# A change to a kernel

A Trainium2 kernel in raw Bass. Each change is traced through the code before it is run; then its result is given, and at the end why.

## The inputs

From the reference program:

~~~python
D_MODEL = 1024
BATCH = 1
SEQ = 512
DEPTH = 2
GRID_W = 64
CTX_LEN = 256
EPS = 1e-6
N_MOD = 6
ATTN_HEADS = 8
ATTN_KV_HEADS = 2
HEAD_DIM = 64
AXIS_DIM = HEAD_DIM // 2
ROPE_THETA = 10000.0
Q_BLOCK = 128
SSM_HEADS = 8
SSM_HEAD_DIM = 64
SSM_D_INNER = SSM_HEADS * SSM_HEAD_DIM
SSM_GROUPS = 2
SSM_STATE = 64
SSM_CONV_W = 3
SSM_CHUNK = 128
SSM_CONV_DIM = SSM_D_INNER + 2 * SSM_GROUPS * SSM_STATE
Q_DIM = ATTN_HEADS * HEAD_DIM
KV_DIM = ATTN_KV_HEADS * HEAD_DIM
IDX_K = Q_DIM
IDX_V = IDX_K + KV_DIM
IDX_Z = IDX_V + KV_DIM
IDX_XBC = IDX_Z + SSM_D_INNER
IDX_DT = IDX_XBC + SSM_CONV_DIM
IN_PROJ_DIM = IDX_DT + 2 * SSM_HEADS
MIX_OUT_DIM = Q_DIM + SSM_D_INNER
SC_CONV_W = 3
FFN_HIDDEN = -(-(8 * D_MODEL) // (3 * 256)) * 256
N_EVEN = (DEPTH + 1) // 2
N_ODD = DEPTH // 2
DEPTH_2 = 1
RWKV_HEADS = 16
RWKV_DIM = RWKV_HEADS * HEAD_DIM
DECAY_LORA = 64
AAA_LORA = 64
GATE_LORA = 160
GN_EPS = HEAD_DIM * 1e-5
DIL_GROUPS = ((128, 1), (512, 4), (2048, 16))
def setup_inputs(seed=0):
    out = dict(first_inputs(seed))
    for name, value in second_inputs(seed + 1).items():
        if name != "x":
            out[name + "_2"] = value
    return out
def setup_inputs(seed=0):
    import zlib
    import numpy as np
    out = dict(_drawn_inputs(seed))
    spreads = {}
    factors = {'ctx': 3.714,
     'hy_q_norm': 8.0,
     'hy_k_norm': 8.0,
     'hy_conv_b': 6.76,
     'hy_d_skip': 7.593,
     'hy_ssm_norm': 3.781,
     'norm_mix_g_2': 4.506,
     'w2_2': 3.586,
     'a0_2': 4.531,
     'k_k_2': 28.87,
     'k_a_2': 3.186,
     'gn_w_2': 39.382,
     'gn_b_2': 42.418,
     'norm_x_g_2': 8.0,
     'norm_mem_g_2': 8.0,
     'norm_ffn_g_2': 15.73,
     'norm_final_g_2': 7.531}
    for name, (base, spread) in spreads.items():
        noise = np.random.default_rng([zlib.crc32(name.encode()), seed]).standard_normal(out[name].shape)
        drawn = base * np.exp(spread * noise) if base else spread * noise
        out[name] = jnp.asarray(drawn.astype(out[name].dtype))
    for name, factor in factors.items():
        out[name] = (out[name] * factor).astype(out[name].dtype)
    return out
~~~

## The kernel

This version passes the check below. Parts that the changes do not touch are left out, as marked.

~~~python
from contextlib import ExitStack
import concourse.bass as bass
import numpy as np
from concourse import mybir
F32 = mybir.dt.float32
F32R = mybir.dt.float32r
ALU = mybir.AluOpType
ACT = mybir.ActivationFunctionType
AXX = mybir.AxisListType.X
AXXY = mybir.AxisListType.XY
ds = bass.ds
P = 128
D = 1024
# ... lines 14 to 17 left out
NT, NC, NA = T // P, TC // P, TA // P
BANK = 512
EPS = 1e-6
HEAD = 64
NPAIR = 4
GRID_W = 64
# ... lines 24 to 32 left out
CHUNK = 64
# ... lines 34 to 71 left out
def const_tables():
# ... lines 73 to 75 left out
    same = (s // HEAD) == (t // HEAD)
# ... lines 77 to 87 left out
    rows = np.repeat(np.arange(T // GRID_W), GRID_W).astype(f)
    cols = np.tile(np.arange(GRID_W), T // GRID_W).astype(f)
# ... lines 90 to 94 left out
    strict, incl = (sc < tc).astype(f), (sc <= tc).astype(f)
# ... lines 96 to 116 left out
    def __init__(self, sem, steps, loop=False):
        self.sem, self.steps, self.n = sem, steps.split(), len(steps.split())
        self.credit, self.at = self.n if loop else 0, 0
    def done(self, step, i=0):
        return i * self.n + (self.credit + self.steps.index(step) + 1)
# ... lines 122 to 124 left out
    def step(self, name):
        assert self.steps[self.at % self.n] == name, (name, self.steps[self.at % self.n])
        self.at += 1
        return 1
# ... lines 129 to 133 left out
        per, within = [0] * SLOTS, []
# ... lines 135 to 144 left out
        _, land, per, within, n = self.stages[name]
# ... lines 146 to 214 left out
def two_blocks(nc, a, consts_d, bias_d, out):
    ctx = ExitStack()
    with ctx:
        def sb(name, n, parts=P):
            return ctx.enter_context(nc.sbuf_tensor(name, [parts, n], F32))
        def sem(name):
            return ctx.enter_context(nc.semaphore(name))
# ... lines 222 to 230 left out
        def part(name, byte, at, *shape):
# ... lines 232 to 237 left out
        PS = ctx.enter_context(nc.psum_tensor("PS", [P, 8, BANK], F32))
        bank = [PS[:, b, :] for b in range(8)]
        def banks(b, n):
            return PS[:, b:b + n, :].rearrange("p b n -> p (b n)")
        CONST = sb("CONST", sum(CONSTS.values()))
        const, _at = {}, 0
        for _name, _n in CONSTS.items():
# ... lines 245 to 304 left out
        def row(name, src, r0=0, c0=0):
# ... lines 306 to 351 left out
        ring.plan("rw", RW_PAIRS - 1, [1, 1, 1, 4])
# ... lines 353 to 364 left out
        in_pe = prog("in_pe", "lead " + " ".join(f"t{m}" for m in range(12)) + " cols")
        in_act = prog("in_act", "lead silu_c silu_cc " + " ".join(f"e{m}" for m in range(12)) + " cols")
        in_dve = prog("in_dve", "eps")
        ada_zero = prog("ada_zero", "first")
        ada_ctx, ada_pe = prog("ada_ctx", "s0 s1 s2 s3", loop=True), prog("ada_pe", "first")
        blocks_pe, blocks_dve = (prog(f"blocks_{e}", " ".join(f"b{b}" for b in range(len(ADA_BLOCKS)))) for e in ("pe", "dve"))
        ada_dve = prog("ada_dve", "mod gain modc gainc")
        norm_lat, norm_ctx = NormStage(prog, "norm_lat", True), NormStage(prog, "norm_ctx", True)
        hy_act = prog("hy_act", "q0 sq0 q1 sq1 root0 k ksq root1 q2 sq2 kroot q3 sq3 root2 z0 root3")
# ... lines 374 to 377 left out
        by_step = lambda names: " ".join(names(g) for g in range(STEPS))
# ... lines 379 to 384 left out
        cv_dve = prog("cv_dve", " ".join(f"a{j} b{j} c{j}" for j in range(XBC_TILES)))
        cv_act = prog("cv_act", " ".join(f"s{j}" for j in range(XBC_TILES)))
        dt_dve = prog("dt_dve", "skip neg abs u d r ru corr pos sp dt dta acs tot wdt")
        dt_act = prog("dt_act", "aexp e l dte dcy")
        ss_pe = prog("ss_pe", " ".join(f"tx{c}" for c in range(NA)) + " tb0 tb1 cb0 cb1 acs tot")
# ... lines 390 to 395 left out
        xw_dve = prog("xw_dve", " ".join(f"x{d}{i}" for i in range(NPAIR) for d in range(2)))
        sl_dve = prog("sl_dve", "xdt0 xdt1 m0 ce0 df2 m1 ce1 df3 "
                      "f_c0 b_c1 f_0 b_3 f_1 b_2 f_2 b_1 f_3 b_0 m2 ce2 ce3 m3 h0 h1 y gy", loop=True)
        ada2_dve = prog("ada2_dve", "g1 g2 g3")
# ... lines 400 to 404 left out
        shifted_parts = "z0 " + " ".join(f"z{k + 1} l{k}" for k in range(KD - 1)) + f" l{KD - 1}"
        all_high = "".join(f" hi{k}" for k in range(KD))
# ... lines 407 to 413 left out
        sl2_dve = prog("sl2_dve", " ".join(f"w{f} v{f} a{f} b{f} c{f} y{f} x{f} l{f}" for f in range(4)), loop=True)
        one_act, one_pe = prog("one_act", " ".join(f"sq{k}" for k in range(KD)) + " root"), prog("one_pe", "ssq")
        one_dve, one_pool = prog("one_dve", "f sq eps rstd"), prog("one_pool", " ".join([f"a{k}" for k in range(1, KD - 1)] + [f"x{k}" for k in range(KD)]))
        both_act = prog("both_act", "scale")
        LEVELS = (2, 4, 8, 16, 32)
        levels = range(len(LEVELS))
        norm_mix2 = ScaleStage(prog, "norm_mix2", "rstd " + " ".join(f"n{k}" for k in range(KD)))
        rl_act = prog("rl_act", "tanh ad gd0 gd1")
        rl_dve = prog("rl_dve", "zero raw0 d0 m0 raw1 d1 m1 raw2 d2 m2")
        front = "cs t km bb rt at0 at bt kt"
        rf_pe, rf_act = prog("rf_pe", "lora kss"), prog("rf_act", "raw0 raw1 raw2 sw aa ksq kroot e1 en")
        rf_dve = prog("rf_dve", f"d1 m1 kkr d0 m0 d2 m2 nmax ninv nk {front} rk")
        rw_steps, rz_steps = {}, {}
        for steps, ahead in ((rw_steps, True), (rz_steps, False)):
            def next_pair(names):
# ... lines 429 to 438 stand in the diff
                            + " ".join(f"z{l}0 z{l}1"
                                       + (next_pair("d1 m1 kkr") if l == 0 else next_pair("d0 m0") if l == 1 else "") for l in levels)
                            + next_pair("nmax ninv nk") + "bv gt0 gt1 dh st1 rq s1 s2 s3 s4 s5 s6" + next_pair("d2 m2") + "ys yc"
                            + next_pair(front) + "grs yn yb out" + next_pair("rk"))
            steps["pool"] = " ".join(f"m{l}0 m{l}1" for l in levels)
        rw_pe, rw_act, rw_dve, rw_pool = (prog(f"rw_{e}", rw_steps[e], loop=True) for e in ("pe", "act", "dve", "pool"))
        rz_pe, rz_act, rz_dve, rz_pool = (prog(f"rz_{e}", rz_steps[e]) for e in ("pe", "act", "dve", "pool"))
        dbias_in = [sem(f"dbias_in{e}") for e in range(2)]
        dw_in, dw_used = [sem(f"dw_in{b}") for b in range(2)], [sem(f"dw_used{b}") for b in range(2)]
        dil_steps = lambda names: " ".join(names(n) for n in range(DIL_STEPS))
        dil_turns = lambda n: " ".join(f"t{n}{g}" for g in range(NG))
# ... lines 450 to 456 left out
        mp_act, mp_dve = (prog(f"mp_{e}", " ".join([f"y{k}" for k in range(KD)] + ["a0", "a1"] + [f"x{k}" for k in range(KD)])) for e in ("act", "dve"))
        mg_act = prog("mg_act", "r a hi", loop=True)
        mg_dve = prog("mg_dve", "r a sum lo", loop=True)
        norm_x2 = ScaleStage(prog, "norm_x2", " ".join(f"l{k}" for k in range(KD)) + " rstd")
        xa_steps = lambda names: " ".join(names(n) for n in range(XA_STEPS))
        ended_head = lambda n: f" o{n // 4 - 1}" if n and n % 4 == 0 else ""
        filled = lambda n, names: "".join(" " + names(*XA_UNITS[u]) for u in XA_FILL.get(n, ()) if names(*XA_UNITS[u]))
        outputs = lambda n, name: "".join(f" {name}{o}" for o in XA_OUT.get(n, ()))
# ... lines 465 to 467 left out
        xa_dve = prog("xa_dve", " ".join(f"{kind}0{j}" for kind in "qk" for j in range(XH)) + " max0 "
                      + xa_steps(lambda n: (f"max{n + 1} " if n + 1 < XA_STEPS else "") + f"inv{n} p{n}" + ended_head(n)
                                 + filled(n, lambda half, kind, j: f"{kind}{half}{j}" if kind != "v" else "") + outputs(n, "c")) + " o3")
        xa_pe = prog("xa_pe", "s0 s1 " + xa_steps(lambda n: (f"s{n + 2}" if n + 2 < XA_STEPS else "") + (f" pv{n // 4 - 1}" if n and n % 4 == 0 else "")
                                                  + "".join(f" c{o}" for o in XA_OUT.get(n, ()) if o % 2 == 0) + f" t{n}") + " pv3 d0 d1 d2 d3")
        norm_ffn2 = ScaleStage(prog, "norm_ffn2", " ".join(f"l{k}" for k in range(KD)) + " rstd")
        ff2_act = prog("ff2_act", " ".join(f"h{f} hi{f}" for f in range(KD)), loop=True)
        ff2_dve = prog("ff2_dve", " ".join(f"r{f} l{f}" for f in range(KD)) + " " + " ".join(f"d{o}" for o in range(KD)), loop=True)
# ... lines 476 to 482 left out
        XNH, XNL = part("XNH", arena_at, 0, KD, T), part("XNL", hxf_at, 0, KD, T)
        HH, HL = part("HH", arena_at, KD * T, FT, T), part("HL", arena_at, (KD + FT) * T, FT, T)
        WH, WL = part("WH", arena_at, (KD + 2 * FT) * T, 2, D), part("WL", arena_at, (KD + 2 * FT) * T + 2 * D, 2, D)
# ... lines 486 to 494 left out
        AR = t_rw(NT, 2, P)
# ... lines 496 to 498 left out
        BKT = t_rw(2, T)
        TOK = t_rw(NT, 5, P)
        GR = t_rw(8, 4, CHUNK)
        XZ, PM, MT = t_rw(2, 2, NT, CHUNK), t_rw(8, CHUNK), t_rw(8, CHUNK)
# ... lines 503 to 513 left out
        YRL, YAL = part("YRL", arena_at, 0, KD, T), part("YAL", arena_at, KD * T, 2, T)
        YAH, YRH = part("YAH", arena_at, (KD + 2) * T, 2, T), part("YRH", arena_at, (KD + 4) * T, KD, T)
        XN2H = part("XN2H", arena_at, (2 * KD + 4) * T, KD, T)
        MGH, MGL = part("MGH", arena_at, (3 * KD + 4) * T, KD, T), part("MGL", arena_at, (4 * KD + 4) * T, KD, T)
# ... lines 518 to 521 left out
        MNH, MNL = part("MNH", arena_at, (5 * KD + 4) * T, KD, TC), part("MNL", arena_at, MN_AT, KD, TC)
        OXH, OXL = part("OXH", arena_at, 0, KD, T), part("OXL", arena_at, KD * T, KD, T)
# ... lines 524 to 530 left out
        def chunk_pairs(b):
            return PS[:, b:b + 2, 0:NT * HEAD].rearrange("p c (t d) -> p t c d", d=HEAD)
# ... lines 533 to 540 left out
        def norm_act(act, st, src, sq, tokens, b, dst=None, gain=None, shift=None, ready=None, weight=None, eps=0):
# ... lines 542 to 554 left out
        def norm_act_out(act, st, dst=None, gain=None, shift=None):
# ... lines 556 to 583 left out
        def scaled_act(act, st, src, dst, gain, sq, ready, weight=None, ks=range(KD)):
# ... lines 585 to 627 left out
        def norm_dve(dve, st, src, dst, tokens, gain=None):
# ... lines 629 to 643 left out
        def tiles(slot, n=KD, width=P):
# ... lines 645 to 650 left out
        def unit_product(pe, name, u, i, dst, rhs, kts, start=True, stop=True, width=P, ready=None):
# ... lines 652 to 657 left out
        def split_product(pe, name, u, i, dst, hi, lo, kts, start=True, stop=True, ready=None):
# ... lines 659 to 668 left out
        def split_pair(pe, name, i, dst, st, hi, lo, apart=4):
# ... lines 670 to 695 left out
        def _(sp):
# ... lines 697 to 718 left out
            def ada_unit(n):
# ... lines 720 to 723 left out
                rows = a["ada_w"][layer].rearrange("(k p) n -> k p n", p=P)[k, :, block * D:(block + 1) * D]
                nc.sync.dma_start(AW[:, u, :], rows).then_inc(aw_in[u], 16)
# ... lines 726 to 757 left out
            for layer in range(2):
                if layer:
                    with sp.Fori(0, 2) as i:
                        for u in range(12):
                            part = (1, 2, 0)[u % 3]
                            s = ring.slot("sc_in", u)
                            sp.wait_ge(freed[s], ring.free("sc_in", u, i))
                            nc.sync.dma_start(tiles(s), w_cols(a["sc_w_in"][0], (i * 4 + (u // 3 + part * KD)) * P)).then_inc(landed[s], 16)
# ... lines 766 to 845 left out
            with sp.Fori(0, 2) as i:
                for u in range(4):
                    s = ring.slot("xa_out", u)
                    rows = a["xa_wo_2"][0].rearrange("(q k p) n -> q p k n", q=2, p=P)[ds(i, 1), :, :, 2 * u * P:2 * (u + 1) * P]
                    sp.wait_ge(freed[s], ring.free("xa_out", u, i))
                    nc.sync.dma_start(tiles(s, XH, 2 * P), rows.rearrange("q p k n -> (q p) k n")).then_inc(landed[s], 16)
# ... lines 852 to 867 left out
        def _(pool):
            start_credit(pool, "pool")
            nc.gpsimd.memset(ROWS[:, 1:NROWG, :], 0.0).then_inc(rows_clear, 1)
            nc.gpsimd.memset(ADA0, 0.0).then_inc(ada_zero.sem, ada_zero.step("first"))
# ... lines 872 to 879 left out
            for part in range(2):
                for g in range(2):
                    nc.gpsimd.dma_start(BC0[0:HEAD, part, g, :], XS[g * HEAD:(g + 1) * HEAD, 4 + part, :]).then_inc(bc_in, 16)
# ... lines 883 to 906 left out
            def level_masks(i, at, p_pe, p_dve, p_pool):
                for l in levels:
                    for e in range(2):
                        if l == 0:
                            pool.wait_ge(p_dve.sem, p_dve.done(f"g{2 + e}", at))
                            pool.wait_ge(rw_pe.sem, rw_pe.before(f"p{len(LEVELS) - 1}{e}", i))
                        else:
                            pool.wait_ge(p_pe.sem, p_pe.done(f"p{l - 1}{e}", at))
                        nc.gpsimd.tensor_tensor(MT[:, 4 * e:4 * e + 4, :], GR[:, 4 * e:4 * e + 4, 0, :],
                                                             mid(const[f"level{LEVELS[l]}"], NT), ALU.mult).then_inc(p_pool.sem, p_pool.step(f"m{l}{e}"))
# ... lines 917 to 931 left out
        def _(pe):
# ... lines 933 to 952 left out
            mm.then_inc(in_pe.sem, in_pe.step("cols"))
            norm_pe(pe, norm_lat, XN_SQ, T, 6)
            norm_pe(pe, norm_ctx, CX_SQ, TC, 5)
            pe.wait_ge(in_act.sem, in_act.done("cols"))
# ... lines 957 to 961 left out
            mm.then_inc(ada_pe.sem, ada_pe.step("first"))
# ... lines 963 to 997 left out
            pe.wait_ge(hy_act.sem, hy_act.done("ksq"))
# ... lines 999 to 1015 left out
            def scores(g):
# ... lines 1017 to 1019 left out
                halves = [slice(e * HEAD, (e + 1) * HEAD) for e in range(2)]
# ... lines 1021 to 1128 left out
            for i in range(NPAIR):
# ... lines 1130 to 1168 left out
                def inside(q):
                    d, e = divmod(q, 2)
                    h = slice(e * HEAD, (e + 1) * HEAD)
                    for c in range(NT):
                        nc.tensor.matmul(bank[5][h, c * P:(c + 1) * P], XDT[:, d, c, h], MSSD[:, q, c, :], start=(d == 0 and c == 0), stop=False)
                def border(q):
                    d, e = divmod(q, 2)
                    h = slice(e * HEAD, (e + 1) * HEAD)
                    for c in range(NT):
                        t = slice(c * P, (c + 1) * P)
# ... lines 1179 to 1205 left out
            def group_out(o, g):
# ... lines 1207 to 1211 left out
                elif g:
# ... lines 1213 to 1232 left out
            def feed_forward(layer):
                scaled_pe(pe, norm_ffn[layer], SQ_MIX2, 6)
                up, down = f"gate_up{layer}", f"down{layer}"
                with pe.Fori(0, FT // 2) as i:
                    for u in range(4):
# ... lines 1238 to 1241 left out
                        elif u > 1:
# ... lines 1243 to 1254 left out
            with pe.Fori(0, 2) as i:
                for u in range(12):
# ... lines 1257 to 1264 left out
                    elif u > 1:
# ... lines 1266 to 1274 left out
            for u, n in enumerate((P, P, GATE_LORA - P)):
# ... lines 1276 to 1284 left out
            halves = [slice(0, HEAD), slice(HEAD, P)]
            items = [(e, t) for e in range(2) for t in range(NT)]
            def decay_products(name, i, p_pe):
                s = ring.slot(name, 3)
                pe.wait_ge(landed[s], ring.arrived(name, 3, i))
                for h, b in zip(halves, (3, 4)):
# ... lines 1291 to 1302 left out
            pe.wait_ge(rf_act.sem, rf_act.done("ksq"))
# ... lines 1304 to 1311 left out
            def pair_pass(i, at, p_pe, p_act, p_dve, p_pool, ahead):
                if ahead:
                    early = lambda ks: projection(2, ks, "raw1")
# ... lines 1315 to 1318 left out
                def projection(u, ks, read):
                    s = ring.slot("rw", u)
                    if ks[0] == 0:
                        bank_read(read)
                        pe.wait_ge(landed[s], ring.arrived("rw", u, i))
# ... lines 1324 to 1341 left out
                if ahead:
# ... lines 1343 to 1347 left out
                    pe.wait_ge(one_act.sem, one_act.done("root"))
                pe.wait_ge(rw_dve.sem, rw_dve.before("kt", i))
                pe.wait_ge(rw_act.sem, rw_act.before("groot", i))
                for t in range(NT):
                    cols = slice(t * P, (t + 1) * P)
                    for n, src in enumerate((AR[:, t, 0, :], BKT[:, 0, cols], BKT[:, 1, cols], PRKV[:, 2, cols])):
                        mm = nc.tensor.transpose(bank[t][:, n * P:(n + 1) * P], src, IDENT)
                    mm.then_inc(p_pe.sem, p_pe.step(f"tr{t}"))
# ... lines 1356 to 1368 stand in the diff
                for t in range(NT):
# ... lines 1370 to 1376 stand in the diff
                for l in levels:
                    for e in range(2):
# ... lines 1379 to 1386 stand in the diff
                    if l:
                        early(range(2 * l - 2, 2 * l - 1))
                    if l == 3 and ahead:
                        pe.wait_ge(p_act.sem, p_act.done("ksq", at))
                        nc.tensor.matmul(bank[6], PAIR_ONES, YS, start=True, stop=True).then_inc(p_pe.sem, p_pe.step("kss"))
                    if l == 4:
                        if ahead:
                            pe.wait_ge(p_act.sem, p_act.done("kroot", at))
                            pe.wait_ge(rw_dve.sem, rw_dve.before("rk", i))
                        else:
                            pe.wait_ge(p_act.sem, p_act.done("akv", at))
                            pe.wait_ge(rw_dve.sem, rw_dve.before("rk", i))
                        nc.tensor.matmul(bank[6], PAIR_ONES, RK, start=True, stop=True).then_inc(p_pe.sem, p_pe.step("bonus"))
                    for e in range(2):
                        pe.wait_ge(p_act.sem, p_act.done(f"pm{l}{e}", at))
# ... lines 1402 to 1420 stand in the diff
                    for own in halves:
                        dst = bank[e][own, t * 2 * HEAD:(t + 1) * 2 * HEAD].rearrange("p (w d) -> p w d", w=2)
                        mm = nc.tensor.matmul(dst, XZ[own, e, 1, t, :], TOK[own, t, 0:5:4, halves[e]], start=True, stop=True)
                mm.then_inc(p_pe.sem, p_pe.step("w"))
                bank_read("raw2" if ahead else "dil")
                lora, n = W[:, ring.slot("rw", 3), :], GATE_LORA - P
                nc.tensor.matmul(bank[7], lora[:, P:2 * P], GD0, start=True, stop=False)
                nc.tensor.matmul(bank[7], lora[0:n, 2 * P:3 * P], GD1[0:n, :], start=False, stop=True).then_inc(freed[ring.slot("rw", 3)], 1)
                pe.wait_ge(p_act.sem, p_act.done("w1", at))
                quads = [(t, c, e) for t in range(NT) for c in range(2) for e in range(2)]
                for t, c, e in quads:
                    own = halves[c]
                    mm = nc.tensor.matmul(bank[4 + c][halves[e], t * HEAD:(t + 1) * HEAD], W21[own, 4 * e + t, 0, :], TOK[own, t, 1, halves[e]], start=True, stop=True)
                mm.then_inc(p_pe.sem, p_pe.step("gt"))
                for t in range(NT):
                    for c, e in ((c, e) for c in range(2) for e in range(2)):
                        own, d = halves[c], halves[e]
                        nc.tensor.matmul(bank[c][d, t * HEAD:(t + 1) * HEAD], TOK[own, t, 1, d], W21[own, 4 * e + t, 1, :], start=True, stop=False)
                    for c, e in ((c, e) for c in range(2) for e in range(2)):
                        own, d = halves[c], halves[e]
                        mm = nc.tensor.matmul(bank[c][d, t * HEAD:(t + 1) * HEAD], TOK[own, t, 2, d], TOK[own, t, 3, d], start=False, stop=True)
                mm.then_inc(p_pe.sem, p_pe.step("h"))
                for t, c, e in quads:
                    own = halves[c]
                    mm = nc.tensor.matmul(bank[2 + c][halves[e], t * CHUNK:(t + 1) * CHUNK], W21[own, 4 * e + t, 0, :], GR[own, 4 * e + t, 1, :], start=True, stop=True)
                mm.then_inc(p_pe.sem, p_pe.step("rq"))
                def inside_rows(tiles_of):
                    for t in tiles_of:
                        for c, e in ((c, e) for c in range(2) for e in range(2)):
                            own, n = halves[c], 4 * e + t
                            nc.tensor.matmul(bank[5 + c][halves[e], t * CHUNK:(t + 1) * CHUNK], W21[own, n, 1, :], GR[own, n, 1, :], start=True, stop=False)
                        for c, e in ((c, e) for c in range(2) for e in range(2)):
                            own, n = halves[c], 4 * e + t
                            mm = nc.tensor.matmul(bank[5 + c][halves[e], t * CHUNK:(t + 1) * CHUNK], TOK[own, t, 3, halves[e]], GR[own, n, 3, :], start=False, stop=True)
                    return mm
                pe.wait_ge(p_dve.sem, p_dve.done("gt1", at))
                for c in range(1, NCHUNK - 1):
# ... lines 1458 to 1463 left out
                    elif c == 2:
# ... lines 1465 to 1467 left out
                for c in range(NCHUNK):
                    for h in halves:
                        t, own = c // 2, halves[c % 2]
                        mm = nc.tensor.matmul(bank[2][h, c * CHUNK:(c + 1) * CHUNK], ST[h, c, :], RQ[h, t, own], start=True, stop=True)
                mm.then_inc(p_pe.sem, p_pe.step("y"))
                if ahead:
                    decay_products("rw", i, p_pe)
# ... lines 1475 to 1485 left out
            def scores(n):
# ... lines 1487 to 1492 left out
                for g in range(NG):
                    mm = nc.tensor.matmul(bank[g][:, 0:(qt + 1) * P], own[halves[e], g, qt * P:(qt + 1) * P], own[halves[e], NG + g, 0:(qt + 1) * P], start=True, stop=True)
# ... lines 1495 to 1503 left out
            def values(n):
# ... lines 1505 to 1509 left out
                for c in range(NT):
                    for g in range(NG):
                        mm = nc.tensor.matmul(bank[5][halves[e], c * P:T], DIL[half][:, 2 * NG + g, c * P + e * HEAD:c * P + (e + 1) * HEAD], PTD[:, g, c, c * P:T],
# ... lines 1513 to 1550 left out
            with pe.Fori(0, KD) as i:
                for u, (hi, lo, kts, parts) in enumerate(operands):
                    pe.wait_ge(mg_dve.sem, mg_dve.before("ra"[u % 2], i))
                    split_product(pe, "merge", u, i, bank[u], hi, lo, kts,
                                  ready={k: (mp_dve.sem, mp_dve.done(step)) for k, step in parts.items()}).then_inc(multiplied, 1)
# ... lines 1556 to 1575 left out
            def value_rows(u, dst):
                s, h, j = ring.slot("xa", u), splits.half("xa", u), XA_UNITS[u][2]
                pe.wait_ge(freed[s], ring.used("xa", u))
                for c in range(NC):
                    t = slice(c * P, (c + 1) * P)
                    for n in range(2):
                        k, w = 2 * j + n, slice(n * XH * P, (n + 1) * XH * P)
# ... lines 1583 to 1586 left out
            def fill(u):
# ... lines 1588 to 1598 left out
                elif (kind, j) in (("q", 1), ("k", 0)):
# ... lines 1600 to 1683 left out
            def ff2_products(i, first):
                for u in range(KD):
# ... lines 1686 to 1689 left out
                    split_product(pe, "ffn2", u, i, bank[u % 4], xn2_hi, xn_lo, KD, ready=raw_parts(norm_ffn2) if first and u == 0 else None).then_inc(multiplied, 1)
# ... lines 1691 to 1730 left out
        def _(act):
# ... lines 1732 to 1748 left out
            act.wait_ge(in_pe.sem, in_pe.done("cols"))
            nc.scalar.activation(COLS[:, P:NROWG * P], bank[7][:, P:NROWG * P], ACT.Copy).then_inc(in_act.sem, in_act.step("cols"))
# ... lines 1751 to 1776 left out
            nc.scalar.activation(KSQ, banks(4, 2)[:, 0:TA], ACT.Square).then_inc(hy_act.sem, hy_act.step("ksq"))
# ... lines 1778 to 1797 left out
            for g in range(STEPS):
# ... lines 1799 to 1811 left out
                elif kind:
# ... lines 1813 to 1837 left out
            for n, (b, w) in enumerate(((6, 4), (0, 2))):
# ... lines 1839 to 1880 left out
            act.wait_ge(ada2_dve.sem, ada2_dve.done("g3"))
# ... lines 1882 to 1901 left out
            def raw(name, u, i, b, p_act):
                act.wait_ge(freed[ring.slot(name, u)], ring.used(name, u, i))
                nc.scalar.activation(RAW[:, u, 1:T + 1], bank[b], ACT.Copy).then_inc(p_act.sem, p_act.step(f"raw{u}"))
# ... lines 1905 to 1907 left out
            def key_squares(at, p_act, p_dve):
                act.wait_ge(p_dve.sem, p_dve.done("kkr", at))
                nc.scalar.activation(YS, KR, ACT.Square).then_inc(p_act.sem, p_act.step("ksq"))
# ... lines 1911 to 1918 left out
            for u in range(3):
                raw("rw_first", u, 0, u, rf_act)
# ... lines 1921 to 1929 left out
            def pair_pass(i, at, p_pe, p_act, p_dve, ahead):
                if ahead:
                    raw("rw", 0, i, 7, p_act)
                else:
                    dilated_out(7, 4, p_act, "dila")
                for t in range(NT):
                    act.wait_ge(p_pe.sem, p_pe.done(f"tr{t}", at))
                    nc.scalar.activation(TOK[:, t, 0:4, :].rearrange("p w d -> p (w d)"), bank[t], ACT.Copy).then_inc(p_act.sem, p_act.step(f"tr{t}"))
                for l in levels:
                    for e in range(2):
                        act.wait_ge(p_pe.sem, p_pe.done(f"p{l}{e}", at))
# ... lines 1941 to 1950 stand in the diff
                    if l == 3 and ahead:
                        key_root(at, p_act, p_pe)
                if ahead:
                    raw("rw", 2, i, 7, p_act)
                else:
                    dilated_out(8, 5, p_act, "dil")
                act.wait_ge(p_pe.sem, p_pe.done("w", at))
                for e in range(2):
                    nc.scalar.activation(W21[:, 4 * e:4 * e + 4, :, :].rearrange("p n w d -> p (n w d)"), bank[e], ACT.Copy).then_inc(p_act.sem, p_act.step(f"w{e}"))
                act.wait_ge(freed[ring.slot("rw", 3)], ring.free("rw", 3, i))
                nc.scalar.activation(GG, bank[7], ACT.Copy).then_inc(p_act.sem, p_act.step("gg"))
                act.wait_ge(p_pe.sem, p_pe.done("yp", at))
                nc.scalar.activation(YP.rearrange("p (t c d) -> p t c d", c=2, d=CHUNK), chunk_pairs(5), ACT.Copy).then_inc(p_act.sem, p_act.step("yp"))
                if ahead:
# ... lines 1965 to 1967 left out
                if ahead:
# ... lines 1969 to 2012 left out
            with act.Fori(0, KD) as i:
                for u, (step, dst) in enumerate((("r", SGR), ("a", SGA))):
# ... lines 2015 to 2039 left out
            def head_out(m):
                act.wait_ge(xa_pe.sem, xa_pe.done(f"pv{m}"))
                ins = nc.scalar.activation(OXH[:, 2 * m:2 * m + 2, :], PS[:, 2:4, :], ACT.Copy)
# ... lines 2043 to 2078 left out
        def _(dve):
# ... lines 2080 to 2092 left out
            dve.wait_ge(ada_zero.sem, ada_zero.done("first"))
            for block, name in enumerate(("ada_shift", "ada_scale")):
# ... lines 2095 to 2104 left out
            dve.wait_ge(in_act.sem, in_act.done("cols"))
            dve.wait_ge(ada_pe.sem, ada_pe.done("first"))
# ... lines 2107 to 2273 left out
            for i in range(NPAIR):
# ... lines 2275 to 2292 left out
                def rows(q):
# ... lines 2294 to 2352 left out
            for n, (at, name, k) in enumerate(((32, "norm_ffn", 0), (N_MOD + 8, "norm_mix", KD), (N_MOD + 32, "norm_ffn", KD))):
# ... lines 2354 to 2356 left out
            dve.wait_ge(ada2_dve.sem, ada2_dve.done("g3"))
# ... lines 2358 to 2364 left out
            def feed_forward(layer):
                shifted_dve(dve, norm_ffn[layer], MOD[:, layer * N_MOD + 24:layer * N_MOD + 32])
                up, down = f"gate_up{layer}", f"down{layer}"
                def hidden_pair(i, first=False):
                    for f in range(2):
                        if first and f == 0:
# ... lines 2371 to 2374 left out
                        if not (first and f == 0):
# ... lines 2376 to 2390 left out
                def down_pass(i, ahead):
                    for u in range(12):
                        f, at = divmod(u, 3)
                        if at < 2 and u + 2 < 12 + ahead:
                            split_unit(dve, down, u + 2, i)
                        if at == 2:
# ... lines 2397 to 2402 left out
                            if u + 2 < 12 + ahead:
# ... lines 2404 to 2418 left out
            for i in range(2):
                for f in range(4):
# ... lines 2421 to 2432 left out
                    for w, (step, before) in enumerate((("a", "v"), ("b", "a"), ("c", "b"))):
# ... lines 2434 to 2469 left out
            for u in range(3):
# ... lines 2471 to 2473 left out
                tt(RAW[0:n, u, 1:T + 1], bank[5 + u][0:n, :], RSTD[0:n, 0:T], ALU.mult).then_inc(rl_dve.sem, rl_dve.step(f"raw{u}"))
                dve.wait_ge(rl_dve.sem, rl_dve.done(f"raw{u}"))
# ... lines 2476 to 2478 left out
            chunks = lambda ap: ap.rearrange("p (c t) -> p c t", t=CHUNK)
# ... lines 2480 to 2482 left out
            two = lambda ap: ap.rearrange("p (n h t) -> p n h t", h=2, t=CHUNK)
            def shift_mix(u, pair, at, p_act, p_dve):
                dve.wait_ge(p_act.sem, p_act.done(f"raw{u}", at))
# ... lines 2486 to 2498 left out
            def decayed(pair, at, p_act, p_dve):
# ... lines 2500 to 2509 left out
                tt(AR[:, :, 1, :], r.rearrange("p (n t) -> p n t", t=P), E1.rearrange("p (n t) -> p n t", t=P), ALU.mult).then_inc(p_dve.sem, p_dve.step("rt"))
                decayed_a = AR[:, :, 0, :].rearrange("p n (h t) -> p n h t", t=CHUNK)
                nc.vector.tensor_copy(decayed_a[:, :, :, 0:1], two(NK)[:, :, :, 0:1]).then_inc(p_dve.sem, p_dve.step("at0"))
                tt(decayed_a[:, :, :, 1:CHUNK], two(NK)[:, :, :, 1:CHUNK], two(E1)[:, :, :, 0:CHUNK - 1], ALU.mult).then_inc(p_dve.sem, p_dve.step("at"))
                tt(BKT[:, 0, :], BB, EN, ALU.mult).then_inc(p_dve.sem, p_dve.step("bt"))
                tt(BKT[:, 1, :], KM, EN, ALU.mult).then_inc(p_dve.sem, p_dve.step("kt"))
# ... lines 2516 to 2524 left out
            dve.wait_ge(one_act.sem, one_act.done("root"))
            nc.vector.reciprocal(YR[:, 2, :], YR[:, 1, :]).then_inc(one_dve.sem, one_dve.step("rstd"))
            def pair_pass(i, at, p_pe, p_act, p_dve, ahead):
                for n, (tp, e) in enumerate(((0, 0), (0, 1), (1, 0), (1, 1))):
                    dve.wait_ge(p_pe.sem, p_pe.done(f"g{tp}", at))
                    own = slice(4 * e + 2 * tp, 4 * e + 2 * tp + 2)
                    tt(GR[:, own, :, :].rearrange("p n w t -> p n (w t)"), bank[(4, 5, 6, 0)[n]].rearrange("p (n t) -> p n t", n=2),
                       mid(const["gram_mask"], 2), ALU.mult).then_inc(p_dve.sem, p_dve.step(f"g{n}"))
# ... lines 2533 to 2541 stand in the diff
                tt(zs, zs, both("ident2"), ALU.add).then_inc(p_dve.sem, p_dve.step("zi"))
                for l in levels:
                    for e in range(2):
                        dve.wait_ge(p_pe.sem, p_pe.done(f"xz{l}{e}", at))
                        dve.wait_ge(p_dve.sem, p_dve.done(f"z{l - 1}{e}" if l else "zi", at))
                        new = slice(0 if l < len(LEVELS) - 1 else NT * CHUNK, 2 * NT * CHUNK)
                        own = XZ[:, e, :, :, :].rearrange("p w t d -> p (w t d)")[:, new]
                        tt(own, own, bank[2 + e][:, new], ALU.add).then_inc(p_dve.sem, p_dve.step(f"z{l}{e}"))
                    if l == 0 and ahead:
                        shift_mix(1, i + 1, at, p_act, p_dve)
                        key_scaled(i + 1, at, p_dve)
                    if l == 1 and ahead:
                        shift_mix(0, i + 1, at, p_act, p_dve)
                if ahead:
                    key_norm(at, p_act, p_dve)
                    dve.wait_ge(p_dve.sem, p_dve.done("nk", at))
                dve.wait_ge(p_pe.sem, p_pe.done("bonus", at))
                tt(BV, bank[6], v, ALU.mult).then_inc(p_dve.sem, p_dve.step("bv"))
                dve.wait_ge(p_pe.sem, p_pe.done("gt", at))
                for e in range(2):
                    h = slice(e * HEAD, (e + 1) * HEAD)
# ... lines 2563 to 2565 left out
                tt(DH.rearrange("p (t c) d -> p t c d", c=2), chunk_pairs(0),
                        chunks(E1)[:, :, CHUNK - 1:CHUNK].broadcast_to([P, NCHUNK, HEAD]).rearrange("p (t c) d -> p t c d", c=2), ALU.mult).then_inc(p_dve.sem, p_dve.step("dh"))
# ... lines 2568 to 2571 left out
                tt(by_chunk(RQ), chunk_pairs(2), by_chunk(AR[:, :, 1, :]), ALU.add).then_inc(p_dve.sem, p_dve.step("rq"))
                for c in range(1, NCHUNK - 1):
                    dve.wait_ge(p_pe.sem, p_pe.done(f"s{c}", at))
                    stt(ST[:, c + 1, :], bank[4][:, c * HEAD:(c + 1) * HEAD], E1[:, (c + 1) * CHUNK - 1:(c + 1) * CHUNK], DH[:, c, :],
                             ALU.mult, ALU.add).then_inc(p_dve.sem, p_dve.step(f"s{c}"))
                if ahead:
# ... lines 2578 to 2583 left out
                if ahead:
# ... lines 2585 to 2594 left out
                if ahead:
# ... lines 2596 to 2600 left out
            def biased(n):
# ... lines 2602 to 2607 left out
                stt(own(n), PS[:, 0:NG, 0:w], HEAD ** -0.5, DBIAS[:, e, :, T - w:T], ALU.mult, ALU.add).then_inc(dl_dve.sem, dl_dve.step(f"b{n}"))
# ... lines 2609 to 2680 left out
            def head_low(m):
                dve.wait_ge(xa_act.sem, xa_act.done(f"o{m}"))
                tt(OXL[:, 2 * m:2 * m + 2, :], PS[:, 2:4, :], OXH[:, 2 * m:2 * m + 2, :], ALU.subtract).then_inc(xa_dve.sem, xa_dve.step(f"o{m}"))
# ... lines 2684 to 2692 left out
            for n in range(XA_STEPS):
# ... lines 2694 to 2702 left out
                for u in XA_FILL.get(n, ()):
                    if XA_UNITS[u][1] == "k":
                        key(u)
                    elif XA_UNITS[u][1] == "q":
# ... lines 2707 to 2728 left out
            def ff2_pass(i, ahead, first=False):
                for f in range(KD):
                    split_unit(dve, "ffn2", f + 2, i)
                    if first and f == 0:
# ... lines 2733 to 2737 left out
                for o in range(KD):
                    if o + 2 < KD + ahead:
# ... lines 2740 to 2764 left out
~~~

## The check

Each version is built for the chip and then run in the instruction-level simulator with its race detector on. The run must end, and the outputs must be finite and agree with the reference within bounds. A version can fail by a data race, a semaphore race, a deadlock, NaN or inf, wrong values, a read of memory that it has not written, or a refusal by the build. The simulator fills memory that was never written with NaN and refuses most reads of bytes that still belong to an earlier tile.

## Change 1, to the kernel above

~~~diff
--- before.py
+++ after.py
@@ -429,10 +429,10 @@
                 return f" {names} " if ahead else " "
             steps["pe"] = ("tr0 tr1 tr2 tr3 g0 g1 ab "
                            + " ".join(f"p{l}0 p{l}1" + (next_pair("kss") if l == 3 else " bonus " if l == 4 else " ") + f"xz{l}0 xz{l}1"
-                                      + (" akv" if l == 0 else "") for l in levels)
+                                      for l in levels)
                            + " w gt h rq s1 s2 yp s3 s4 s5 s6 y" + next_pair("lora") + "mean var")
             steps["act"] = (("raw0" if ahead else "dila") + " tr0 tr1 tr2 tr3 "
-                            + " ".join(f"pm{l}0 pm{l}1" + (next_pair("raw1") + "akv" if l == 0 else next_pair("ksq") if l == 1
+                            + " ".join(f"pm{l}0 pm{l}1" + (next_pair("raw1") if l == 0 else " akv" + next_pair("ksq") if l == 1
                                                            else next_pair("kroot") if l == 3 else "") for l in levels)
                             + (" raw2 " if ahead else " dil ") + "w0 w1 gg yp" + next_pair("sw aa") + "csq" + next_pair("dil e1 en") + "groot")
             steps["dve"] = ("g0 g1 g2 g3 xa za xi zi "
@@ -1356,13 +1356,19 @@
                 for t in range(NT):
                     if t == 2:
                         pe.wait_ge(p_act.sem, p_act.done("tr0", at))
-                    for w in range(2):
+                    for part in ("strict", "rows", "keys"):
                         for e, h in enumerate(halves):
                             for c, own in enumerate(halves):
                                 cols = slice(t * P + c * CHUNK, t * P + (c + 1) * CHUNK)
-                                at_col = (t % 2) * 4 * CHUNK + w * 2 * CHUNK
-                                dst = bank[(4, 5, 6, 0)[2 * (t // 2) + e]][own, at_col:at_col + 2 * CHUNK]
-                                mm = nc.tensor.matmul(dst.rearrange("p (w t) -> p w t", w=2), BKT[h, w, cols], AR[h, t, :, own], start=True, stop=True)
+                                at_col = (t % 2) * 4 * CHUNK + ("strict", "rows", "keys").index(part) * CHUNK
+                                gram = bank[(4, 5, 6, 0)[2 * (t // 2) + e]]
+                                if part == "strict":
+                                    mm = nc.tensor.matmul(gram[halves[1 - c], at_col:at_col + CHUNK], BKT[h, 0, cols], AR[h, t, 0, own], start=True, stop=True)
+                                elif part == "rows":
+                                    mm = nc.tensor.matmul(gram[own, at_col:at_col + CHUNK], BKT[h, 0, cols], AR[h, t, 1, own], start=True, stop=True)
+                                else:
+                                    dst = gram[own, at_col:at_col + 2 * CHUNK].rearrange("p (w t) -> p w t", w=2)
+                                    mm = nc.tensor.matmul(dst, BKT[h, 1, cols], AR[h, t, :, own], start=True, stop=True)
                     if t % 2:
                         mm.then_inc(p_pe.sem, p_pe.step(f"g{t // 2}"))
                 pe.wait_ge(p_act.sem, p_act.done("tr2", at))
@@ -1370,7 +1376,11 @@
                     for e, h in enumerate(halves):
                         for c, own in enumerate(halves):
                             cols = slice(t * P + c * CHUNK, t * P + (c + 1) * CHUNK)
-                            mm = nc.tensor.matmul(bank[1 + e][own, t * CHUNK:(t + 1) * CHUNK], AR[h, t, 0, own], BKT[h, 0, cols], start=True, stop=True)
+                            nc.tensor.matmul(bank[1 + e][halves[1 - c], t * CHUNK:(t + 1) * CHUNK], AR[h, t, 0, own], BKT[h, 0, cols], start=True, stop=True)
+                    for e, h in enumerate(halves):
+                        for c, own in enumerate(halves):
+                            cols = slice(t * P + c * CHUNK, t * P + (c + 1) * CHUNK)
+                            mm = nc.tensor.matmul(bank[1 + e][own, (NT + t) * CHUNK:(NT + t + 1) * CHUNK], BKT[h, 0, cols], AR[h, t, 0, own], start=True, stop=True)
                 mm.then_inc(p_pe.sem, p_pe.step("ab"))
                 if ahead:
                     projection(1, range(0, 5), "raw0")
@@ -1379,8 +1389,12 @@
                         pe.wait_ge(p_pool.sem, p_pool.done(f"m{l}{e}", at))
                         pe.wait_ge(p_dve.sem, p_dve.done(f"z{l - 1}{e}" if l else "xi", at))
                         for t in range(NT):
-                            for own in halves:
-                                mm = nc.tensor.matmul(bank[e][own, t * CHUNK:(t + 1) * CHUNK], MT[own, 4 * e + t, :], XZ[own, e, 0, t, :], start=True, stop=True)
+                            n = 4 * e + t
+                            for c, own in enumerate(halves):
+                                far = halves[1 - c]
+                                mm = nc.tensor.matmul(bank[e][own, t * CHUNK:(t + 1) * CHUNK], MT[far, n, :], XZ[far, e, 0, t, :], start=True, stop=True)
+                                if l == 1:
+                                    mm = nc.tensor.matmul(bank[6][own, n * HEAD:(n + 1) * HEAD], GR[own, n, 2, :], TOK[own, t, 3, halves[e]], start=True, stop=True)
                         mm.then_inc(p_pe.sem, p_pe.step(f"p{l}{e}"))
                     if l == 0 and ahead:
                         projection(1, range(5, KD), "raw0")
@@ -1402,19 +1416,14 @@
                         pe.wait_ge(p_dve.sem, p_dve.done(f"z{l - 1}{e}" if l else "zi", at))
                         for t in range(NT):
                             n, cols = 4 * e + t, slice(t * CHUNK, (t + 1) * CHUNK)
-                            for own in halves:
+                            for c, own in enumerate(halves):
                                 if l < len(LEVELS) - 1:
-                                    nc.tensor.matmul(bank[2 + e][own, cols], XZ[own, e, 1, t, :], PM[own, n, :], start=True, stop=True)
+                                    nc.tensor.matmul(bank[2 + e][halves[1 - c], cols], XZ[own, e, 1, t, :], PM[own, n, :], start=True, stop=True)
                             for own in halves:
                                 mm = nc.tensor.matmul(bank[2 + e][own, NT * CHUNK + t * CHUNK:][:, 0:CHUNK], PM[own, n, :], XZ[own, e, 1, t, :], start=True, stop=True)
                         mm.then_inc(p_pe.sem, p_pe.step(f"xz{l}{e}"))
                     if l:
                         early(range(2 * l - 1, 2 * l))
-                    if l == 0:
-                        for n, (e, t) in enumerate(items):
-                            for own in halves:
-                                mm = nc.tensor.matmul(bank[6][own, n * HEAD:(n + 1) * HEAD], GR[own, n, 2, :], TOK[own, t, 3, halves[e]], start=True, stop=True)
-                        mm.then_inc(p_pe.sem, p_pe.step("akv"))
                 pe.wait_ge(p_act.sem, p_act.done("akv", at))
                 pe.wait_ge(p_dve.sem, p_dve.done(f"z{len(LEVELS) - 1}1", at))
                 for n, (e, t) in enumerate(items):
@@ -1941,10 +1950,10 @@
                         if l:
                             act.wait_ge(p_pe.sem, p_pe.done(f"xz{l - 1}{e}", at))
                         nc.scalar.activation(PM[:, 4 * e:4 * e + 4, :].rearrange("p n t -> p (n t)"), bank[e][:, 0:NT * CHUNK], ACT.Copy).then_inc(p_act.sem, p_act.step(f"pm{l}{e}"))
-                    if l == 0:
-                        if ahead:
-                            raw("rw", 1, i, 7, p_act)
-                        act.wait_ge(p_pe.sem, p_pe.done("akv", at))
+                    if l == 0 and ahead:
+                        raw("rw", 1, i, 7, p_act)
+                    if l == 1:
+                        act.wait_ge(p_pe.sem, p_pe.done("p11", at))
                         nc.scalar.activation(TOK[:, :, 4, :].rearrange("p t (e d) -> p t e d", e=2), bank[6].rearrange("p (e t d) -> p t e d", e=2, t=NT), ACT.Copy).then_inc(p_act.sem, p_act.step("akv"))
                     if l == 1 and ahead:
                         key_squares(at, p_act, p_dve)
@@ -2533,9 +2542,8 @@
                 both = lambda name: const[name].unsqueeze(1).unsqueeze(1).broadcast_to([P, 2, NT, CHUNK])
                 xs, zs = XZ[:, :, 0, :, :], XZ[:, :, 1, :, :]
                 dve.wait_ge(p_pe.sem, p_pe.done("ab", at))
-                dve.wait_ge(p_dve.sem, p_dve.done("g3", at))
                 tt(xs, PS[:, 1:3, 0:NT * CHUNK].rearrange("p e (t d) -> p e t d", t=NT), both("level1_t"), ALU.mult).then_inc(p_dve.sem, p_dve.step("xa"))
-                tt(zs, GR[:, :, 0, :].rearrange("p (e t) d -> p e t d", e=2), both("level1"), ALU.mult).then_inc(p_dve.sem, p_dve.step("za"))
+                tt(zs, PS[:, 1:3, NT * CHUNK:2 * NT * CHUNK].rearrange("p e (t d) -> p e t d", t=NT), both("level1"), ALU.mult).then_inc(p_dve.sem, p_dve.step("za"))
                 dve.wait_ge(p_dve.sem, p_dve.done("xa", at))
                 tt(xs, xs, both("ident2"), ALU.add).then_inc(p_dve.sem, p_dve.step("xi"))
                 dve.wait_ge(p_dve.sem, p_dve.done("za", at))
~~~

### Trace

1. The hunks, in order.
   - Step lists: `akv` leaves the `pe` list. In `act` it moves from after `pm00 pm01` to after `pm10 pm11`.
   - Gram products (banks 4, 5, 6, 0): split into `strict`, `rows`, `keys`. `strict` goes to the opposite partition half.
   - `ab`: the first product goes to the opposite half of bank 1+e. A second product fills columns 256 to 511.
   - `p{l}{e}`: reads `MT[far]` and `XZ[far, e, 0]`. At l = 1 the `akv` products into bank 6 join it.
   - `xz{l}{e}`: the first product goes to `halves[1 - c]` of bank 2+e. The old `akv` block goes.
   - Scalar: the copy to `TOK[:, :, 4, :]` moves to l = 1 and waits on `p11`.
   - Vector: the wait on `g3` goes. `za` reads PSUM banks 1 and 2 instead of `GR`.

2. Do the step lists match the issue order?
   - Scalar with `ahead`: pm00, pm01, raw1, pm10, pm11, akv, ksq. The code issues `raw("rw", 1, ...)` at l = 0, then at l = 1 the copy and `key_squares`. The strings agree.
   - Without `ahead`, `next_pair` returns a blank, giving pm00 pm01 pm10 pm11 akv, which also agrees.
   - The pe list holds p10 p11 xz10 xz11 with no akv, and the removed block held the only printed `p_pe.step("akv")`. The printed scalar wait on it became `p11`. These counts close.

3. Is the gram layout kept?
   - Before, w = 0 filled columns 0 to 127 with b·a and b·r, and w = 1 filled 128 to 255 with k·a and k·r.
   - Now `strict` fills 0 to 63, `rows` 64 to 127, and `keys` 128 to 255 as two windows. For odd t the base is 256. All 512 columns are filled on both halves.
   - Only window 0 swaps halves. Its printed reader is the GpSimd product into `MT`. The other printed reads of `GR` use windows 1, 2 and 3 in the own half.
   - The masks are built in partly unprinted lines. `strict, incl = (sc < tc)...` does not show whether both halves are equal, so nothing rests on it.

4. Does the level algebra stay in matching halves?
   - For chunk c, X sits in half 1−c (first `ab` product), Z in half c (second product), and MT in half 1−c.
   - `p`: `MT[far]` with `XZ[far, e, 0]` contracts over one half and lands in `bank[e][own]`. PM is therefore in the own half.
   - `xz` first product: `XZ[own, e, 1]` with `PM[own]` lands in the far half, where X lives. The second lands in the own half, where Z lives.
   - The vector add `tt(own, own, bank[2 + e][new], ALU.add)` is partition by partition, so both updates meet their operands. `w` reads Z in its own half. The values close, given masks alike in both halves.

5. Does dropping the wait on `g3` leave a read or overwrite unordered?
   - `za` no longer reads `GR`. It reads columns 256 to 511 of banks 1 and 2, written before the increment of `ab`, which the vector queue awaits.
   - The list is g0 g1 g2 g3 xa za xi zi. `xi` waits for the count of `xa`, which includes g3.
   - The first overwrite of a bank `za` reads is `p01` in bank 1. It waits for `xi`, whose count includes `za`. `xz00` in bank 2 waits for `zi`.
   - `p00` overwrites bank 0, which g3 reads. Its wait on `xi` also counts g3. Ordered.

6. Is bank 6 safe for the moved `akv`?
   - g2 reads the gram in bank 6. `p10` waits for `z00`, whose count is past g3, so that read is over and `GR` window 2 is complete.
   - `TOK[own, t, 3, ...]` needs the scalar copies tr0 to tr3. `PE` awaited pm00 and pm01 before `xz00` and `xz01`, and those counts come after tr3.
   - The scalar copy waits on `p11`, the last akv product.
   - The next writer is `kss` at l = 3, which waits for `ksq`, counted after akv. Without `ahead`, `bonus` waits for `akv` itself. This closes.

7. Are there circular waits?
   - `early` at l = 1 reads through `raw1`, which the scalar queue issues right after pm01. `PE` has issued the rest of projection 1 after p01, so raw1 does not depend on akv.
   - The scalar akv needs `p11`, which needs z01, m11 and earlier work only. No cycle appears.

8. Which row tile writes which PSUM bank and quadrant? The Trainium skill's PSUM page says that two TensorE writes from different row tiles of one tiling mode into one bank and quadrant, at the same time, raise a collision. In-order starts on the queue do not prevent it, because small tiles run concurrently.
   - Gram: the contraction half is h, chosen by e, and the bank is also chosen by e. One row tile per bank. `ab` uses bank 1+e with rows h. Safe.
   - `p`: quadrants `own` of bank e come only from row half far. The interleaved akv reads row half own, but writes bank 6. Safe.
   - `xz`: write r→q for rows r to output half q, all in bank 2+e. For t = 0 the order is 0→64, 64→0, then 0→0, 64→64. Output half 0 of bank 2 gets `64→0` at columns 0 to 63, then `0→0` at columns 256 to 319, with nothing awaited between.
   - At t = 1 the order starts with 0→64 directly after 64→64: the same bank and half, from the other row tile.
   - The middle trips l = 1 to 3 repeat it. At l = 4 the first products are skipped, leaving only own→own, so the last trip is clean.

9. Does a wait inside `xz` separate these writes? The waits on `pm{l}{e}` and `z{l - 1}{e}` (or `zi`) stand before `for t in range(NT)`. Inside it are only matmuls, with one increment on the last. Nothing orders a row-0 product with a row-64 product.
   - The old code wrote both products from row half own to output half own, so each quadrant had one row tile.
   - Neighbouring code splits such pairs by bank: `bank[4 + c][halves[e], ...]`, `bank[c][d, ...]`, `bank[5 + c][halves[e], ...]`. The new first product breaks that separation.
   - Disjoint columns do not help, since the page guards by bank and quadrant. Each matmul has 64 fp32 columns, well above the 4 at which the error was measured.

10. Are the operands legal? Every slice starts at partition 0 or 64, and each lhsT shares its half with its rhs. Output halves differing from input halves already occur in `gt`, so crossed tiles build. The widest new output is 128 columns inside one bank.

11. Weighing. Data flow, counts and bank 6 reuse close. The single fault found is the pair of row tiles in banks 2 and 3, met first at `xz00` of the first pair and repeated on every level but the last. It is an unordered bank conflict. The doubt is whether the race detector models conflicts between two TensorE writes; if it does not, the numerical path looks sound. The forecast is a PSUM bank conflict in the `xz` products.

Verdict before the run: it fails with a data race (chance of passing: 42 in 100).

### Result

The version failed with a data race.

~~~text
PsumBankConflict: PSUM bank conflict (core 0): PE WRITE(PS) and the earlier PE WRITE(PS) both use PSUM bank 2, partitions 0-31, and nothing orders them: the earlier instruction is PE instruction #5122 and engine PE is only synchronized with PE instructions through #5109. PSUM collision: two Tensor Engine matmuls from different row tiles (stationary operands at SBUF partitions 64 and 0, tiling mode 64x64) write the same PSUM bank quadrant (partitions 0-63 and 0-63) without ordering. The PE array runs different row tiles of one tiling mode concurrently; on trn2 this is NRT error 1004 (PSUM_COLLISION) at 4 or more fp32 columns per matmul and silently wrong sums at 1-2 columns.
Prior Instruction I-4445 :  PE Matmult out=[dt.float32@PS_set+1024:[[4096, 64], [1, 64]]] in=[dt.float32@ARENA_set+2023939:[[31296, 64], [1, 64]], dt.float32@ARENA_set+2023171:[[31296, 64], [1, 64]]] start_tensor_calc=True stop_tensor_calc=True tile_size=(64, 64) tile_position=(64, 0) 
Current Instruction I-4446 :  PE Matmult out=[dt.float32@PS_set+1280:[[4096, 64], [1, 64]]] in=[dt.float32@ARENA_set+20227:[[31296, 64], [1, 64]], dt.float32@ARENA_set+20995:[[31296, 64], [1, 64]]] start_tensor_calc=True stop_tensor_calc=True tile_size=(64, 64) tile_position=(0, 0) 
~~~

## Trying a fix

Steps 8 and 9 found this: the message's row tiles 64 and 0 write bank 2 at offsets 1024 and 1280, columns 0 and 256, in `xz00`. A repair must give each row tile its own bank within a quadrant; X keeps bank 2 + e, Z moves to 4 + e.

~~~diff
--- before.py
+++ after.py
@@ -1421,5 +1421,5 @@
                                     nc.tensor.matmul(bank[2 + e][halves[1 - c], cols], XZ[own, e, 1, t, :], PM[own, n, :], start=True, stop=True)
                             for own in halves:
-                                mm = nc.tensor.matmul(bank[2 + e][own, NT * CHUNK + t * CHUNK:][:, 0:CHUNK], PM[own, n, :], XZ[own, e, 1, t, :], start=True, stop=True)
+                                mm = nc.tensor.matmul(bank[4 + e][own, cols], PM[own, n, :], XZ[own, e, 1, t, :], start=True, stop=True)
                         mm.then_inc(p_pe.sem, p_pe.step(f"xz{l}{e}"))
                     if l:
@@ -2553,7 +2553,7 @@
                         dve.wait_ge(p_pe.sem, p_pe.done(f"xz{l}{e}", at))
                         dve.wait_ge(p_dve.sem, p_dve.done(f"z{l - 1}{e}" if l else "zi", at))
-                        new = slice(0 if l < len(LEVELS) - 1 else NT * CHUNK, 2 * NT * CHUNK)
-                        own = XZ[:, e, :, :, :].rearrange("p w t d -> p (w t d)")[:, new]
-                        tt(own, own, bank[2 + e][:, new], ALU.add).then_inc(p_dve.sem, p_dve.step(f"z{l}{e}"))
+                        first = 0 if l < len(LEVELS) - 1 else 1
+                        own = XZ[:, e, first:2, :, :].rearrange("p w t d -> p w (t d)")
+                        tt(own, own, PS[:, 2 + e + 2 * first:6:2, 0:NT * CHUNK], ALU.add).then_inc(p_dve.sem, p_dve.step(f"z{l}{e}"))
                     if l == 0 and ahead:
                         shift_mix(1, i + 1, at, p_act, p_dve)
~~~

Each quadrant of banks 2 to 5 now gets `xz` products from one row tile. Banks 4 and 5 are free after g0 and g1, which the wait for `zi` covers, and `gt` follows the wait for `z41`. Counts are unchanged. The risks are a left-out use of banks 4 or 5 during the levels, likely absent because projections seem to use bank 7, and the stepped PSUM slice. Both look small, so a pass is likely. Chance of passing: 82 in 100.

The patched version passed the check.

The pass confirms the fault is cured: each quadrant of banks 2 to 5 now takes `xz` products from one row tile. No wait is added and the swapped halves stay; the price is banks 4 and 5 held through the levels. The "must" in the try was too strict: an ordering between the two writes would also have been a repair. The try rested on left-out lines for any other use of banks 4 and 5; the check found no clash there. That the clash arose in `xz00` is likely, as the message names no level. No printed place needs the same mend; the patched version was not run on a chip.

## Why change 1 failed

The deciding rule, from the PSUM page of the Trainium skill, is that two row tiles of one tiling mode may not write one bank and quadrant unordered; disjoint columns do not help. Before the change both `xz` products went from `own` to `own`, so each quadrant had one row tile.

A chip would be expected to raise the error too: the page measured error 1004 at 4 or more columns, and these products have 64. Not run on one.

The trace in hindsight. The forecast of a data race was right. Step 8 decided it by naming the two writes in bank 2, and step 9 by showing that no wait lies between them; both hold. Step 3 left the masks open because their lines are left out; the patched version keeps the swapped halves and passes, so their values hold in the simulator. The result settles step 11's doubt whether the detector models conflicts between two TensorE writes.

To carry over. When a change moves the output of a matmul that uses only a part of the array's rows, list for every PSUM bank and quadrant which row tiles write it with no wait that orders them; two row tiles of one tiling mode there need separate banks or quadrants, or an ordering, however disjoint their columns.
